# A change to a kernel

A Trainium2 kernel in Tile. Each change is traced through the code before it is run; then its result is given, and at the end why.

## The inputs

From the reference program:

~~~python
D_MODEL = 1024
BATCH = 1
SEQ = 128
DEPTH = 2
DEC_BATCH = 1
DEC_SEQ = 1024
PAST_LEN = 256
GRID_W = 64
N_MIXERS = 2
N_POOL_LAYERS = (DEPTH + 1) // 2
N_SSD_LAYERS = DEPTH // 2
POOL_WINDOWS = (2, 4, 8, 16)
POOL_GROUPS = len(POOL_WINDOWS)
POOL_CH = D_MODEL // POOL_GROUPS
D_INNER = 2 * D_MODEL
HEAD_DIM = 64
SSD_HEADS = D_INNER // HEAD_DIM
SSD_GROUPS = 8
HEADS_PER_GROUP = SSD_HEADS // SSD_GROUPS
D_STATE = 128
D_CONV = 4
CHUNK = 128
CONV_CH = D_INNER + 2 * SSD_GROUPS * D_STATE
IN_PROJ_COLS = D_INNER + CONV_CH + 2 * SSD_HEADS
NORM_GROUP = D_INNER // SSD_GROUPS
FFN_HIDDEN = -(-8 * D_MODEL // (3 * 256)) * 256
ALPHA = float((2 * DEPTH) ** 0.25)
BETA = float((8 * DEPTH) ** -0.25)
LN_EPS = 1e-5
RMS_EPS = 1e-5
kernel_name = "hybrid_pool_ssd_diffusion_step"
_drawn_inputs = setup_inputs
def setup_inputs(seed: int = 0) -> dict:
    key = jax.random.key(seed)
    ks = jax.random.split(key, 24)
    f32 = jnp.float32
    nrm = lambda k, shape, s: jax.random.normal(k, shape, f32) * s
    dt0 = jnp.exp(jax.random.uniform(ks[11], (N_SSD_LAYERS, 2, SSD_HEADS), f32, np.log(1e-3), np.log(1e-1)))
    return {
        "x_prompt": nrm(ks[0], (BATCH, SEQ, D_MODEL), 1.0),
        "x_sample": nrm(ks[1], (DEC_BATCH, DEC_SEQ, D_MODEL), 1.0),
        "c": nrm(ks[2], (DEC_BATCH, D_MODEL), 1.0),
        "state_ssm": nrm(ks[3], (DEC_BATCH, N_SSD_LAYERS, 2, SSD_HEADS, HEAD_DIM, D_STATE), 0.5),
        "c_ctx": nrm(ks[4], (D_MODEL,), 1.0),
        "w_ada": nrm(ks[5], (DEPTH, D_MODEL, 6 * D_MODEL), 0.5 * D_MODEL ** -0.5),
        "b_ada": nrm(ks[6], (DEPTH, 6 * D_MODEL), 0.02),
        "w_pool": nrm(ks[7], (N_POOL_LAYERS, POOL_GROUPS, POOL_CH, POOL_CH), BETA * POOL_CH ** -0.5),
        "pool_scale": 1.0 + nrm(ks[8], (N_POOL_LAYERS, D_MODEL), 0.02),
        "ssd_w_in": nrm(ks[9], (N_SSD_LAYERS, D_MODEL, IN_PROJ_COLS), D_MODEL ** -0.5),
        "ssd_conv_w": nrm(ks[10], (N_SSD_LAYERS, D_CONV, CONV_CH), D_CONV ** -0.5),
        "ssd_conv_b": nrm(ks[12], (N_SSD_LAYERS, CONV_CH), 0.02),
        "ssd_dt_bias": dt0 + jnp.log(-jnp.expm1(-dt0)),
        "ssd_a_log": jnp.log(jax.random.uniform(ks[13], (N_SSD_LAYERS, 2, SSD_HEADS), f32, 1.0, 16.0)),
        "ssd_d": 1.0 + nrm(ks[14], (N_SSD_LAYERS, SSD_HEADS), 0.02),
        "ssd_norm_w": 1.0 + nrm(ks[15], (N_SSD_LAYERS, D_INNER), 0.02),
        "ssd_w_out": nrm(ks[16], (N_SSD_LAYERS, D_INNER, D_MODEL), BETA * D_INNER ** -0.5),
        "ffn_w_in": nrm(ks[17], (DEPTH, D_MODEL, 2 * FFN_HIDDEN), D_MODEL ** -0.5),
        "ffn_w_out": nrm(ks[18], (DEPTH, FFN_HIDDEN, D_MODEL), BETA * FFN_HIDDEN ** -0.5),
        "ln1_g": 1.0 + nrm(ks[19], (DEPTH, D_MODEL), 0.02),
        "ln1_b": nrm(ks[20], (DEPTH, D_MODEL), 0.02),
        "ln2_g": 1.0 + nrm(ks[21], (DEPTH, D_MODEL), 0.02),
        "ln2_b": nrm(ks[22], (DEPTH, D_MODEL), 0.02),
    }
def setup_inputs(seed=0):
    import zlib
    import numpy as np
    out = dict(_drawn_inputs(seed))
    spreads = {}
    factors = {}
    for name, (base, spread) in spreads.items():
        noise = np.random.default_rng([zlib.crc32(name.encode()), seed]).standard_normal(out[name].shape)
        drawn = base * np.exp(spread * noise) if base else spread * noise
        out[name] = __import__('jax').numpy.asarray(drawn.astype(out[name].dtype))
    for name, factor in factors.items():
        out[name] = (out[name] * factor).astype(out[name].dtype)
    return out
~~~

## The kernel

This version passes the check below. Parts that the changes do not touch are left out, as marked.

~~~python
import itertools
from contextlib import ExitStack
import numpy as np
import concourse.bass as bass
import concourse.tile as tile
from concourse import mybir
from concourse.masks import make_identity
from concourse._compat import with_exitstack
F16 = mybir.dt.float16
BF16 = mybir.dt.bfloat16
F32 = mybir.dt.float32
I32 = mybir.dt.int32
AF = mybir.ActivationFunctionType
ALU = mybir.AluOpType
PSUM = bass.MemoryType.PSUM
DRAM = bass.MemoryType.DRAM
P = 128
DM = 1024
KD = DM // P
TS, TP = 1024, 128
NT = TS + TP
CW = 384
NCH = 3
HID = 2816
KH = HID // P
DI = 2048
NG = 8
ALPHA = float(4.0 ** 0.25)
EPS = 1e-5
GRID_W = 64
WINS = (2, 4, 8, 16)
SW = 256.0
SX = 16.0
INV = 1.0 / (SW * SX)
XW = 1158
PO = 1027
NCHK = 9
LN = 10
ZF = 16
NY = 4
YW = 1156
TMP = {"sg": 2, "sq": 2, "axl": 2, "axo": 2, "t": 2}
VOFF = 109568
VB = 26
ARENA = VOFF + VB * CW * 4
SEGS = [[(0, 384, 0)], [(0, 384, 0)], [(0, 256, 0), (256, 384, 1)]]
GW = [384, 384, 387]
GSEG = [[(0, 384, 0, 0)], [(0, 384, 0, 0)], [(0, 256, 0, 0), (256, 384, 1, 3)]]
# ... lines 49 to 62 left out
        def cnt(n):
            pos = np.arange(n)
            return np.clip(pos + right + 1, 0, n) - np.clip(pos - left, 0, n)
# ... lines 66 to 69 left out
def hybrid_kernel(ctx: ExitStack, tc: tile.TileContext, x_prompt, x_sample, c, state_ssm, c_ctx, w_ada, b_ada, w_pool,
# ... lines 71 to 74 left out
    mm = nc.tensor.matmul
    cst = ctx.enter_context(tc.tile_pool(name="cst", bufs=1))
    wp = ctx.enter_context(tc.tile_pool(name="wp", bufs=1))
    vp = ctx.enter_context(tc.tile_pool(name="vp", bufs=1))
    tp = ctx.enter_context(tc.tile_pool(name="tp", bufs=1))
    pp = ctx.enter_context(tc.tile_pool(name="pp", bufs=1, space=PSUM))
    dp = ctx.enter_context(tc.tile_pool(name="dp", bufs=1, space=DRAM))
    arena = vp.tile([P, ARENA // 4], F32, name="arena")
    weights = wp.tile([P, 10 * 1024], F32, name="weights")
    def view(off, shape, dt=F32, of=arena):
        n = int(np.prod(shape)) * (4 if dt == F32 else 2)
        n4 = (n + 3) // 4
        assert off % 4 == 0 and off + n <= of.shape[1] * 4, (off, shape)
        a = of[:, off // 4:off // 4 + n4]
        if dt != F32:
            a = a.bitcast(dt)
        if len(shape) > 1:
            names = "abcdef"[:len(shape)]
            a = a.rearrange(f"p ({' '.join(names)}) -> p {' '.join(names)}", **dict(zip(names[1:], shape[1:])))
        return a
    class Ring:
        def __init__(self, off, shape, dt, n):
            size = (int(np.prod(shape)) * (4 if dt == F32 else 2) + 3) // 4 * 4
            self.bufs = [view(off + i * size, shape, dt) for i in range(n)]
            self.end = off + n * size
            self.at = 0
        def __call__(self):
            self.at += 1
            return self.bufs[(self.at - 1) % len(self.bufs)]
    class Slots:
        def __init__(self, first, n):
            self.first, self.n, self.at = first, n, 0
        def __call__(self, shape, dt=F32, pair=False):
            if pair:
                self.at += self.at % 2
            off = (self.first + self.at % self.n) * 4096
            self.at += 1 + pair
            return view(off, shape, dt, weights)
    WS, WH = Slots(0, 4), Slots(4, 6)
    own = Slots(8, 2)
    uid = [0]
    def nm(s):
        uid[0] += 1
        return f"{s}_{uid[0]}"
    def tmp(tag, w=CW):
        return tp.tile([P, w], F32, tag=tag, bufs=TMP[tag], name=nm(tag))
    vfree, vheld = list(range(VB)), {}
    def vtile(shape=(CW,), dt=F32):
        slot = vfree.pop(0)
        a = view(VOFF + slot * CW * 4, shape, dt)
        vheld[id(a)] = a, slot
        return a
    def release(*tiles):
        for a in tiles:
            vfree.append(vheld.pop(id(a))[1])
    def htile():
        return vtile((2, CW), F16)
    def psum(tag, shape):
        return pp.tile(shape, F32, tag=tag, bufs=3 if tag == "mm" else 1, name=nm(tag))
    ident = cst.tile([P, P], F32, name="ident")
    make_identity(nc, ident)
    onesd = cst.tile([P, P], F32, name="onesd")
    nc.vector.memset(onesd, 1.0 / DM)
    eps = cst.tile([P, 1], F32, name="eps")
    nc.vector.memset(eps, EPS)
    def columns(parts, name):
        n = sum(x.shape[0] for x in parts)
        rows = tmp("sg", P)
        at = 0
        for x in parts:
            nc.sync.dma_start(rows[at:at + x.shape[0], :], x)
            at += x.shape[0]
        pt = psum("b0", [P, 512])
        nc.tensor.transpose(pt[:, :n], rows[:n, :], ident[:n, :n])
        out = cst.tile([P, n], F32, name=name)
        nc.vector.tensor_copy(out, pt[:, :n])
        return out
    def rowsof(x):
        return x.rearrange("l (r p) -> (l r) p", p=P)
    scT = cst.tile([P, KD, 32], F32, name="scT")
# ... lines 155 to 170 left out
    pm = psum("b1", [P, 512])
    mm(pm[:, :64], onesd, colB[:, 0:64], start=True, stop=True)
    pms = cst.tile([P, 8], F32, name="pms")
    nc.vector.tensor_reduce(out=pms, in_=pm[:, :64].rearrange("p (a k) -> p a k", k=8), axis=mybir.AxisListType.X,
                            op=ALU.add)
    for s in range(2):
        tg = cst.tile([P, 2, KD], F32, name=f"axg{s}")
        nc.vector.tensor_scalar(out=tg, in0=lng[s], scalar1=ALPHA, scalar2=None, op0=ALU.mult)
        tb = cst.tile([P, 2, KD], F32, name=f"axb{s}")
        mcol = pms[:, 4 * s + 2:4 * s + 4]
        nc.vector.tensor_tensor(out=tb, in0=lnb[s], in1=mcol.unsqueeze(2).to_broadcast([P, 2, KD]), op=ALU.subtract)
        nc.vector.tensor_scalar(out=tb, in0=tb, scalar1=ALPHA, scalar2=None, op0=ALU.mult)
        axg.append(tg)
        axb.append(tb)
    mod = [cst.tile([P, 6, KD, 2], F32, name=f"mod{l}") for l in range(2)]
    stage = [Slots(0, 8), Slots(8, 2), ("b2", "b4")]
    def ada(l, v):
        ps = psum(stage[2][v % 2], [P, 512])
        for kp in range(4):
            ws = stage[0]([2, DM], pair=True)
            nc.sync.dma_start(ws, w_ada[l, :, v * DM:(v + 1) * DM].rearrange("(j k p) n -> k p j n", j=2, p=P)[kp])
            for b in range(2):
                for j in range(2):
                    q = 2 * j + b
                    mm(ps[32 * q:32 * q + 32, :], scT[:, j * 4 + kp, :], ws[:, j, b * 512:(b + 1) * 512], start=kp == 0, stop=kp == 3)
            yield
        ev = stage[1]([512])
        nc.scalar.copy(ev, ps)
        pt = psum("b3", [P, 4, 2, 2, 32])
        for blk in range(4):
            nc.tensor.transpose(pt[:, blk], ev[:, blk * P:(blk + 1) * P], ident)
        for b in range(2):
            out = mod[l][:, v, 4 * b:4 * b + 4, :]
            bias = bada[:, l, v, 4 * b:4 * b + 4].unsqueeze(2).to_broadcast([P, 4, 2])
            nc.vector.tensor_tensor(out=out, in0=pt[:, :, 0, b, 0:2], in1=bias, op=ALU.add)
            nc.vector.tensor_tensor(out=out, in0=pt[:, :, 1, b, 0:2], in1=out, op=ALU.add)
        if v in (1, 4):
            nc.vector.tensor_scalar(out=mod[l][:, v], in0=mod[l][:, v], scalar1=1.0, scalar2=None, op0=ALU.add)
        yield
    def run(gen):
        for _ in gen:
            pass
    def run_some(gen, n):
        for _ in range(n):
            next(gen, None)
    def chain(*gens):
        for g_ in gens:
            yield from g_
    def bc2(col):
        return col.unsqueeze(2).to_broadcast([P, KD, 2])
    def mod_affine(l, s, nl, v):
        a = cst.tile([P, KD, 2], F32, name=nm("ma"))
        b = cst.tile([P, KD, 2], F32, name=nm("mb"))
        nc.vector.tensor_tensor(out=a, in0=mod[nl][:, v + 1], in1=bc2(lng[s][:, l]), op=ALU.mult)
        nc.vector.tensor_scalar(out=a, in0=a, scalar1=SX, scalar2=None, op0=ALU.mult)
        nc.vector.tensor_tensor(out=b, in0=mod[nl][:, v + 1], in1=bc2(lnb[s][:, l]), op=ALU.mult)
        nc.vector.tensor_tensor(out=b, in0=b, in1=mod[nl][:, v], op=ALU.add)
        nc.vector.tensor_scalar(out=b, in0=b, scalar1=SX, scalar2=None, op0=ALU.mult)
        return a, b
    def gate(l, v, mul=None, scale=INV):
        g = cst.tile([P, KD, 2], F32, name=nm("gate"))
        nc.vector.tensor_scalar(out=g, in0=mod[l][:, v], scalar1=scale, scalar2=None, op0=ALU.mult)
        if mul is not None:
            nc.vector.tensor_tensor(out=g, in0=g, in1=bc2(mul), op=ALU.mult)
        return g
    def load_w(src, cols=P, staged=False, wh=None):
        nk = src.shape[0] // P
        st = WS([8, P])
        nc.sync.dma_start(st[:, :nk, :cols], src.rearrange("(k p) n -> p k n", p=P))
        if wh is None:
            wh = WH([2, 8, P], F16)
        nc.scalar.activation(wh[:, 0, :nk, :cols], st[:, :nk, :cols], AF.Copy, scale=SW)
        nc.vector.scalar_tensor_tensor(out=wh[:, 1, :nk, :cols], in0=st[:, :nk, :cols], scalar=SW,
                                       in1=wh[:, 0, :nk, :cols], op0=ALU.mult, op1=ALU.subtract)
        return (wh, st) if staged else wh
    def product_steps(ps, whs, rhs, cols=P, done=None):
        nk = sum(n for _, n in whs)
        k = 0
        for wh, n in whs:
            for i in range(n):
                mm(ps, wh[:, 0, i, :cols], rhs(k, 0), start=k == 0, stop=False)
                mm(ps, wh[:, 0, i, :cols], rhs(k, 1), start=False, stop=False)
                mm(ps, wh[:, 1, i, :cols], rhs(k, 0), start=False, stop=k == nk - 1)
                k += 1
                if k == nk and done:
                    done()
                yield
    def product(ps, whs, rhs, cols=P):
        run(product_steps(ps, whs, rhs, cols))
    def weave(main, ns, filler, nf):
        due = 0.0
        for _ in main:
            due += nf / ns
            while due >= 0.999:
                due -= 1.0
                next(filler, None)
        run(filler)
    def ln_stats_add(st, m, cc, d):
        sd, sq = st["acc"][cc]
# ... lines 270 to 280 left out
    def new_stats(off):
        acc = [view(off + cc * 2 * CW * 4, [2, CW]) for cc in range(NCH)]
        return {"acc": [(a[:, 0], a[:, 1]) for a in acc], "first": {}}
    def ln_moments(st, cc):
        mean, var = st["acc"][cc]
        p1, p2 = psum("b0", [P, CW]), psum("b1", [P, CW])
        for i, ps in enumerate((p1, p2)):
            mm(ps, onesd, st["acc"][cc][i], start=True, stop=cc < NCH - 1)
            if cc == NCH - 1:
                mm(ps, onesd, st["last"][i], start=False, stop=True)
        nc.scalar.copy(mean, p1)
        nc.scalar.activation(var, p1, AF.Square)
        nc.vector.tensor_tensor(out=var, in0=p2, in1=var, op=ALU.subtract)
        nc.scalar.activation(var, var, AF.Sqrt, bias=eps)
        nc.vector.reciprocal(var, var)
    def spill(d, m, cc, l, s, ax_dst):
        ax = tmp("axo")
        nc.scalar.activation(ax, d, AF.Identity, scale=axg[s][:, l, m:m + 1], bias=axb[s][:, l, m:m + 1])
        nc.sync.dma_start(ax_dst[m, cc], ax)
        if dbg and (l, s) in dbg:
            o = tmp("axo")
            nc.scalar.activation(o, d, AF.Identity, scale=lng[s][:, l, m:m + 1], bias=lnb[s][:, l, m:m + 1])
            nc.sync.dma_start(dbg[l, s][m * P:(m + 1) * P, cc * CW:(cc + 1) * CW], o)
    def modulated(d, m, cc, affine, h):
        a, b = affine
        t = tmp("t")
        hh = h[m, cc] = htile()
        for s0, s1, q in SEGS[cc]:
            nc.scalar.activation(hh[:, 0, s0:s1], d[:, s0:s1], AF.Identity, scale=a[:, m, q:q + 1], bias=b[:, m, q:q + 1])
            if m % 2:
                nc.scalar.activation(t[:, s0:s1], d[:, s0:s1], AF.Identity, scale=a[:, m, q:q + 1], bias=b[:, m, q:q + 1])
            else:
                nc.vector.tensor_scalar(out=t[:, s0:s1], in0=d[:, s0:s1], scalar1=a[:, m, q:q + 1],
                                        scalar2=b[:, m, q:q + 1], op0=ALU.mult, op1=ALU.add)
        nc.vector.tensor_tensor(out=hh[:, 1], in0=t, in1=hh[:, 0], op=ALU.subtract)
    def ln_chunk(st, dt, cc, l, s, affine, ax_dst, h):
        ln_moments(st, cc)
        yield 0
        mean, rstd = st["acc"][cc]
        for m in range(KD):
            d = dt[m, cc]
            (nc.gpsimd if m % 2 else nc.vector).tensor_tensor(out=d, in0=d, in1=mean, op=ALU.subtract)
            nc.vector.tensor_tensor(out=d, in0=d, in1=rstd, op=ALU.mult)
            modulated(d, m, cc, affine, h)
            spill(d, m, cc, l, s, ax_dst)
            release(d)
            yield
    def ax_scratch(name):
        return dp.tile([KD, NCH, P, CW], F32, name=name)
    def residual(dt, st, m, cc, ps, g, ax_src, segs=None):
        axl = tmp("axl")
        nc.sync.dma_start(axl, ax_src[m, cc])
        d = dt[m, cc] = vtile()
        for s0, s1, q, off in segs or GSEG_PLAIN[cc]:
            nc.vector.scalar_tensor_tensor(out=d[:, s0:s1], in0=ps[:, s0 + off:s1 + off], scalar=g[:, m, q:q + 1],
                                           in1=axl[:, s0:s1], op0=ALU.mult, op1=ALU.add)
        ln_stats_add(st, m, cc, d)
    GSEG_PLAIN = [[(a, b, q, 0) for a, b, q in seg] for seg in SEGS]
    def first_block(units, gens):
        for cc in range(NCH):
            us = units(cc)
            gen, n = gens[cc] if cc < len(gens) else (iter(()), 0)
            per = -(-n // len(us))
            for u in us:
                if cc == NCH - 1:
                    u()
                run_some(gen, per)
                if cc < NCH - 1:
                    u()
            if cc + 1 >= len(gens) or gens[cc + 1][0] is not gen:
                run(gen)
    def by_chunks(products, ln, rate):
        gens = []
        for cc in range(NCH):
# ... lines 355 to 362 left out
        if len(gens) == NCH:
            run(gens.pop(0))
        return [(gens[0], LN), (gens[-1], LN)]
    def pair_src(l, j):
        return [ffn_w_in[l, :, c * HID + j * P:c * HID + (j + 1) * P] for c in range(2)]
    def pair_w(l, j):
        return [load_w(x) for x in pair_src(l, j)]
    ax = ax_scratch("ax0")
    h = {}
    xhl = view(0, [NCHK, 2, DM], F16)
    mxr = Ring(3 * 2 * CW * 2, [2, CW], F16, 4)
    hxr = Ring(mxr.end, [CW], F32, 4)
    PACC = hxr.end
# ... lines 376 to 378 left out
    bandp = view(78080, [4 * P], F16)
    zero16 = view(79104, [P], F16)
    wph = view(79360, [2, 4, 2, 256], F16)
    invb = view(87552, [4, NT])
    ninv = t_inv.shape[1] // 4
    invs = view(105984, [4, ninv])
    ident16 = view(109312, [P], F16)
    nc.vector.tensor_copy(ident16, ident)
    nc.vector.memset(zero16, 0.0)
    xv = {}
    for t in range(NCHK):
        nc.sync.dma_start(xt[t], x_sample[0, t * P:(t + 1) * P, :] if t < 8 else x_prompt[0])
    nc.sync.dma_start(invs.rearrange("p a b -> p (a b)"), t_inv.to_broadcast([P, 4 * ninv]))
    bands = []
    for src in (t_band, t_bandp):
        for c0 in range(0, src.shape[1], CW):
            bst = tmp(("axl", "axo", "sq", "t")[len(bands) % 4])
            c1 = min(c0 + CW, src.shape[1])
            nc.sync.dma_start(bst[:, :c1 - c0], src[:, c0:c1])
            bands.append(bst)
    for gi in range(4):
        rows = TS // GRID_W
        nc.gpsimd.tensor_tensor(out=invb[:, gi, :TS].rearrange("p (r c) -> p r c", r=rows),
                                in0=invs[:, gi, :rows].unsqueeze(2).to_broadcast([P, rows, GRID_W]),
                                in1=invs[:, gi, rows:rows + GRID_W].unsqueeze(1).to_broadcast([P, rows, GRID_W]),
                                op=ALU.mult)
        nc.gpsimd.tensor_copy(invb[:, gi, TS:], invs[:, gi, rows + GRID_W:])
    for t in range(NCHK):
        nc.scalar.activation(xhl[:, t, 0], xt[t], AF.Copy, scale=SX)
        nc.vector.scalar_tensor_tensor(out=xhl[:, t, 1], in0=xt[t], scalar=SX, in1=xhl[:, t, 0], op0=ALU.mult,
                                       op1=ALU.subtract)
    early = chain(ada(0, 0), ada(0, 1))
    for cc in range(NCH):
        for m in range(KD):
            ps = psum(("mm", "b0", "mm", "b1")[m % 4], [P, CW])
            for i in range(3):
                for hl in range(2):
                    mm(ps[:, i * P:(i + 1) * P], xhl[:, 3 * cc + i, hl, m * P:(m + 1) * P], ident16, start=hl == 0,
                       stop=hl == 1)
            xv[m, cc] = vtile()
            if m % 2:
                nc.vector.tensor_scalar(out=xv[m, cc], in0=ps, scalar1=1.0 / SX, scalar2=None, op0=ALU.mult)
            else:
                nc.scalar.activation(xv[m, cc], ps, AF.Copy, scale=1.0 / SX)
        run_some(early, 2)
    for dst, src, bsts in ((band, t_band, bands[:6]), (bandp, t_bandp, bands[6:])):
        for i, bst in enumerate(bsts):
            c1 = min((i + 1) * CW, src.shape[1])
            nc.vector.tensor_copy(dst[:, i * CW:c1], bst[:, :c1 - i * CW])
    run(early)
    wpst = stage[0]([4, 2, 256], pair=True)
    nc.sync.dma_start(wpst, w_pool[0].rearrange("g (k p) d -> p g k d", p=P))
    for gi in range(0, 4, 2):
        wst = wpst[:, gi:gi + 2]
        nc.scalar.activation(wph[:, 0, gi:gi + 2], wst, AF.Copy, scale=SW)
        nc.vector.scalar_tensor_tensor(out=wph[:, 1, gi:gi + 2], in0=wst, scalar=SW, in1=wph[:, 0, gi:gi + 2],
                                       op0=ALU.mult, op1=ALU.subtract)
    band_at = [0]
    for k in WINS:
        band_at.append(band_at[-1] + (k + 1) * GRID_W)
    def windows(cc):
        nr = 6 if cc < 2 else 4
        for m in range(KD):
            gi = m // 2
            k = WINS[gi]
            left, right = k // 2, k - 1 - k // 2
            ps = psum(f"b{m % 2}" if cc else "mm", [P, CW])
            mm(ps, zero16, xhl[:, 0, 0, 0:CW], start=True, stop=False)
            ops = []
            for t in range(8):
                r0, r1 = max(6 * cc, 2 * t - right), min(6 * cc + nr, 2 * t + 2 + left)
                if r0 >= r1:
                    continue
                rel = band_at[gi] + (r0 - 2 * t + right) * GRID_W
                for hl in range(2):
                    ops.append((ps[:, (r0 - 6 * cc) * GRID_W:(r1 - 6 * cc) * GRID_W],
                                xhl[:, t, hl, m * P:(m + 1) * P], band[:, rel:rel + (r1 - r0) * GRID_W]))
            if cc == 2:
                for hl in range(2):
                    ops.append((ps[:, 256:384], xhl[:, 8, hl, m * P:(m + 1) * P], bandp[:, gi * P:(gi + 1) * P]))
            for i, (out, a, b) in enumerate(ops):
                mm(out, a, b, start=False, stop=i == len(ops) - 1)
            nc.vector.tensor_tensor(out=wm[m, cc], in0=ps, in1=invb[:, gi, cc * CW:(cc + 1) * CW], op=ALU.mult)
    windows(0)
    for v in (2, 3, 4):
        run(ada(0, v))
    g_pool = gate(0, 2, pscale, INV / ALPHA)
    eps0 = cst.tile([P, 1], F32, name="eps0")
    nc.vector.memset(eps0, EPS / ALPHA ** 2)
    sh1, sc1 = mod[0][:, 0], mod[0][:, 1]
    stage[:] = WS, WS, ("b2", "b2")
    side = chain(ada(0, 5), *[ada(1, v) for v in range(6)])
    aff = mod_affine(0, 0, 0, 3)
    def pool_chunk(cc):
        early = cc == 0
        acc, mean, rstd = (view(PACC + (3 * cc + i) * CW * 4, [CW]) for i in range(3))
        if early:
            acc = vtile()
        for gi in range(4):
            mixed = []
            run_some(side, 1)
            for o in range(2):
                m = 2 * gi + o
                w = wm[m, cc]
                hx = tmp("sg") if early else hxr()
                for s0, s1, q in SEGS[cc]:
                    nc.scalar.activation(w[:, s0:s1], w[:, s0:s1], AF.Identity, scale=sc1[:, m, q:q + 1],
                                         bias=sh1[:, m, q:q + 1])
                    nc.vector.tensor_scalar(out=hx[:, s0:s1], in0=xv[m, cc][:, s0:s1], scalar1=sc1[:, m, q:q + 1],
                                            scalar2=sh1[:, m, q:q + 1], op0=ALU.mult, op1=ALU.add)
                (nc.gpsimd if m % 2 else nc.vector).tensor_tensor(out=w, in0=w, in1=hx, op=ALU.subtract)
                if early:
                    mx = tmp(("axl", "axo")[o])[:, :].bitcast(F16).rearrange("p (a b) -> p a b", a=2)
                else:
                    mx = mxr()
                nc.scalar.activation(mx[:, 0], w, AF.Copy, scale=SX)
                nc.vector.scalar_tensor_tensor(out=mx[:, 1], in0=w, scalar=SX, in1=mx[:, 0], op0=ALU.mult,
                                               op1=ALU.subtract)
                mixed.append(mx)
            for o in range(2):
                m = 2 * gi + o
                ps = psum("mm", [P, CW])
                ops = []
                for k2 in range(2):
                    for wl, xl in ((0, 0), (0, 1), (1, 0)):
                        ops.append((wph[:, wl, gi, k2, o * P:(o + 1) * P], mixed[k2][:, xl]))
                for i, (a, b) in enumerate(ops):
                    mm(ps, a, b, start=i == 0, stop=i == len(ops) - 1)
                d = xv[m, cc]
                for s0, s1, q in SEGS[cc]:
                    nc.vector.scalar_tensor_tensor(out=d[:, s0:s1], in0=ps[:, s0:s1], scalar=g_pool[:, m, q:q + 1],
# ... lines 510 to 513 left out
        p1 = psum("b0", [P, CW])
        mm(p1, onesd, acc, start=True, stop=True)
        if early:
            release(acc)
        nc.scalar.copy(mean, p1)
        p2 = psum("b1", [P, CW])
        for m in range(KD):
            d = xv[m, cc]
            nc.vector.tensor_tensor(out=d, in0=d, in1=mean, op=ALU.subtract)
            sq = tmp("sq")
            nc.scalar.activation(sq, d, AF.Square)
            if early:
                mm(p2, onesd, sq, start=m == 0, stop=m == KD - 1)
            elif m % 2:
                nc.vector.tensor_tensor(out=sq, in0=sq, in1=last, op=ALU.add)
                mm(p2, onesd, sq, start=m == 1, stop=m == KD - 1)
            last = sq
            yield
        nc.scalar.activation(rstd, p2, AF.Sqrt, bias=eps0)
        nc.vector.reciprocal(rstd, rstd)
        for i in range(KD + KD * early):
            m = i % KD
            d = xv[m, cc]
            if i < KD:
                nc.vector.tensor_tensor(out=d, in0=d, in1=rstd, op=ALU.mult)
                spill(d, m, cc, 0, 0, ax)
            if i >= KD * early:
                modulated(d, m, cc, aff, h)
                release(d)
            yield
    lead = pool_chunk(0)
    run_some(lead, 4)
    windows(1)
    windows(2)
    run(lead)
    ws0 = [pair_w(0, j) for j in range(3)]
    lead = [(pool_chunk(1), 21), (pool_chunk(2), 21)]
    if stop == "pool":
        for g_, _ in lead:
            run(g_)
        return
    TILE = 2 * CW * 2
    PARTS = ((0, 8), (8, 16), (16, KH))
    s_tmp = Ring(36 * TILE, [4, P], F32, 4)
    s_blk = Ring(s_tmp.end, [4, 2, 4, P], F16, 2)
    TB = VOFF - 18 * TILE
    ACC = VOFF - 6 * CW * 4
    assert s_blk.end <= TB
    def half_tile(i):
        return view(i * TILE, [2, CW], F16)
    HT = [[half_tile(i) for i in range(a, a + 4)] for a in (30, 16, 25, 20)]
    HB11, HB22 = [half_tile(i) for i in (0, 1, 11, 12)], [half_tile(i) for i in (2, 13, 14, 15)]
    HB21 = [half_tile(i) for i in (34, 35, 29, 24)]
    H2 = [half_tile(i) for i in range(3, 11)]
    FIRST = [view(i * TILE, [CW]) for i in range(20, 26)]
    WLAST = [view((18 + 2 * m) * TILE, [2, KH - PARTS[2][0], P], F16) for m in range(KD)]
    HLAST = {(j, cc): half_tile(3 * (j - PARTS[2][0]) + cc) for j in range(*PARTS[2]) for cc in range(NCH)}
    def ffn(l, h, ax_src, lead, ws, side, ln_of, final=None):
        w_in, w_out = ffn_w_in[l], ffn_w_out[l]
        by_half, by_turn = (slice(0, 4), slice(4, 8)), (slice(0, 8, 2), slice(1, 8, 2))
        n_first = len(ws)
        t_in, hold, spare = [], {}, []
        axs = [ax_src] + [ax_scratch(f"axh{l}{p}") for p in range(2)]
        def next_spare():
            spare.append(spare.pop(0))
            return spare[-1]
        def hrhs(cc):
            return lambda k, hl: h[k, cc][:, hl]
        def split(o, x):
            nc.scalar.copy(o[:, 0], x)
            nc.vector.tensor_tensor(out=o[:, 1], in0=x, in1=o[:, 0], op=ALU.subtract)
        def sums(out, b11, b12, b21, b22, eng):
            t1, t2, t3, t4 = (tmp(("axl", "axo")[i % 2]) for i in range(4))
            for i, (t, x, y) in enumerate(((t1, b12, b11), (t2, b22, t1), (t3, b22, b12), (t4, b21, t2))):
                eng.tensor_tensor(out=t, in0=x, in1=y, op=ALU.subtract)
                split(out[i], t)
        def stream_sums():
            for k in range(4):
                f = []
                for (kk, cc), tag in zip(((k, 0), (k, 1), (k + 4, 0), (k + 4, 1)), ("sq", "sq", "t", "t")):
                    x = tmp(tag)
                    nc.gpsimd.tensor_tensor(out=x, in0=h[kk, cc][:, 0], in1=h[kk, cc][:, 1], op=ALU.add)
                    f.append(x)
                t_in.append([view(TB + (17 - 4 * k - i) * TILE, [2, CW], F16) for i in range(4)])
                sums(t_in[k], *f, nc.vector)
                yield
        def store_hidden(j, cc, gate_, up, k):
# ... lines 601 to 609 left out
            elif cc <= j % 2:
                split(((HB11,), (HB21, HB22))[j % 2][cc][j % 8 // 2], val)
            pair = [(2 * (j // 2) + r, c) for r in range(2) for c in range(2)]
            if all(x in hold for x in pair):
                sums(HT[j % 8 // 2], *[hold.pop(x) for x in pair], nc.vector)
        def silu(x):
            sg = tmp("sg")
            nc.scalar.activation(sg, x, AF.Silu, scale=INV)
            return sg
        def unit_steps(j, cc, w):
            pg = psum("mm", [P, CW])
            product(pg, [(w[0], KD)], hrhs(cc))
            sg = silu(pg)
            yield
            pu = psum("mm", [P, CW])
            product(pu, [(w[1], KD)], hrhs(cc))
            store_hidden(j, cc, sg, pu, SX * INV)
        def unit(j, cc, w):
            run(unit_steps(j, cc, w))
        def strassen_w(src, halves):
            (w1, r1), (w2, r2) = [load_w(x, staged=True) for x in src]
            a11, a12, a21, a22 = [x[:, y] for x in (r1, r2) for y in halves]
            blk = s_blk()
            s1, s2, s3, s4 = (s_tmp() for _ in range(4))
            for i, (t, x, y, op) in enumerate(((s1, a21, a22, ALU.add), (s2, s1, a11, ALU.subtract),
                                               (s3, a11, a21, ALU.subtract), (s4, a12, s2, ALU.subtract))):
                nc.gpsimd.tensor_tensor(out=t, in0=x, in1=y, op=op)
                nc.scalar.activation(blk[:, i, 0], t, AF.Copy, scale=SW)
                nc.vector.scalar_tensor_tensor(out=blk[:, i, 1], in0=t, scalar=SW, in1=blk[:, i, 0], op0=ALU.mult,
                                               op1=ALU.subtract)
            return w1, w2, blk, (w1[:, :, halves[0]], w1[:, :, halves[1]], w2[:, :, halves[1]])
        banks = itertools.cycle(("b0", "b1"))
        def strassen(w, t_blk, b11, b21, b22, between):
            _, _, blk, (a11, a12, a22) = w
            def prod(ps, a, b, more=False):
                for k in range(4):
                    for i, (wl, xl) in enumerate(((0, 0), (0, 1), (1, 0))):
                        mm(ps, a[:, wl, k], b[k][:, xl], start=k + i == 0 and not more, stop=k == 3 and i == 2,
                           skip_group_check=more)
            def ts(i):
                return [row[i] for row in t_blk]
# ... lines 651 to 654 left out
            prod(y, blk[:, 0], ts(0))
            prod(x, blk[:, 1], ts(1), True)
            nc.scalar.copy(u2, x)
            prod(z, a12, b21)
            nc.vector.tensor_tensor(out=u1, in0=z, in1=u1, op=ALU.add)
            yield 0, 0, u1
            prod(x, blk[:, 2], ts(2), True)
            nc.scalar.copy(u3, x)
            between()
            prod(x, a22, ts(3), True)
            nc.vector.tensor_tensor(out=u3, in0=y, in1=u3, op=ALU.add)
            yield 1, 0, x
            yield 1, 1, u3
            prod(y, blk[:, 3], b22, True)
            nc.vector.tensor_tensor(out=u2, in0=y, in1=u2, op=ALU.add)
            yield 0, 1, u2
        class In:
            def __init__(self, j):
                self.j = j
            def weights(self):
                return strassen_w(pair_src(l, self.j), by_half)
            def chunk2(self, w):
                return unit_steps(self.j, 2, w)
            def chunks01(self, w, between):
                c = {}
                for r, cc, x in strassen(w, t_in, *([h[k + 4 * i, c_] for k in range(4)] for i, c_ in ((0, 0), (1, 0), (1, 1))),
                                         between):
                    c[r, cc] = silu(x) if r == 0 else x
                    if (1 - r, cc) in c:
                        store_hidden(self.j, cc, c[0, cc], c[1, cc], SX * INV)
        class Out:
            def __init__(self, p, m):
                self.p, self.m = p, m
            def weights(self):
                r0 = 8 * P * self.p
                return strassen_w([w_out[r0:r0 + 8 * P, m * P:(m + 1) * P] for m in (self.m, self.m + 1)], by_turn)
            def add(self, m, cc, c):
                x = next_spare()
                nc.sync.dma_start(x, axs[self.p][m, cc])
                for s0, s1, q in SEGS[cc]:
                    nc.vector.scalar_tensor_tensor(out=x[:, s0:s1], in0=c[:, s0:s1], scalar=gate_out[:, m, q:q + 1],
                                                   in1=x[:, s0:s1], op0=ALU.mult, op1=ALU.add)
                nc.sync.dma_start(axs[self.p + 1][m, cc], x)
            def chunk2(self, w):
                for r in range(2):
                    ps = psum("mm", [P, CW])
                    product(ps, [(w[r], 8)], lambda k, hl: H2[k][:, hl])
                    self.add(self.m + r, 2, ps)
                    yield
            def chunks01(self, w, between):
                for r, cc, x in strassen(w, HT, HB11, HB21, HB22, between):
                    self.add(self.m + r, cc, x)
# ... lines 707 to 713 left out
        def prepare():
            nxt.append(tasks[0].weights())
            yield
            yield from stream_sums()
        first_block(lambda cc: [lambda j=j: unit(j, cc, ws[j]) for j in range(n_first)], lead + [(prepare(), 6)])
        release(*[h[k, 1] for k in range(4)])
        held = [vtile() for _ in range(6)]
        spare += held + [view(TB + i * TILE, [CW]) for i in range(2)]
        gate_out = gate(l, 5)
        if l == 0:
            WH.n, WH.at = 4, 2
            stage[:] = own, own, ("b2", "b2")
        for i, task in enumerate(tasks):
            w = nxt.pop(0)
# ... lines 728 to 731 left out
            if isinstance(task, In):
                run_some(side, 1)
            if i == 0:
                run(direct)
                direct = tasks[1].chunk2(nxt[0])
                next(direct)
            task.chunks01(w, lambda: run(direct))
            if isinstance(task, In):
                run_some(side, 1)
            for m in range(KD)[2 * max(i - n_last, 0):2 * max(i - n_last + 1, 0)]:
                load_w(w_out[j0 * P:j1 * P, m * P:(m + 1) * P], wh=WLAST[m])
        run(side)
        release(*held, *[h[k, cc] for k in range(KD) for cc in range(NCH) if (cc, k // 4) != (1, 0)])
        dts, st = {}, new_stats(ACC) if ln_of else None
        def products(cc):
            for m in range(KD):
                ps = psum("mm", [P, CW])
                product(ps, [(WLAST[m], j1 - j0)], lambda k, hl: HLAST[j0 + k, cc][:, hl])
                if final:
                    final[0](m, cc, ps, gate_out, axs[2])
                else:
                    residual(dts, st, m, cc, ps, gate_out, axs[2])
                yield
        if final:
            for gen, _ in by_chunks(products, final[1], 1):
                run(gen)
            return
        return by_chunks(products, lambda cc: ln_of(st, dts, cc), 2)
    ax1 = ax_scratch("ax1")
    h1 = {}
    def ln_mid(st, dts, cc):
        if cc == 0:
            ln_mid.aff = mod_affine(0, 1, 1, 0)
        return ln_chunk(st, dts, cc, 0, 1, ln_mid.aff, ax1, h1)
    usr = dp.tile([NCHK, 64, 3 * 4 * P + P], BF16, name="usr")
    usl = dp.tile([NCHK, 64, 3, P], BF16, name="usl")
    def clear():
        zeros = own([208])
        nc.vector.memset(zeros, 0.0)
        for ci in range(NCHK):
            for hf in range(2):
                nc.sync.dma_start(usr[ci].rearrange("q s -> (q s)").rearrange("(a p s) -> a p s", a=2, p=P)[hf],
                                  zeros.bitcast(BF16))
            yield
    esc = dp.tile([NCHK, 64, P], F32, name="esc")
# ... lines 777 to 780 left out
    tri = cst.tile([P, 2, P], F32, name="tri")
# ... lines 782 to 786 left out
    dcol = cst.tile([P, 16], F32, name="dcol")
# ... lines 788 to 792 left out
    nw16 = cst.tile([P, 16], F32, name="nw16")
    nc.vector.tensor_scalar(out=nw16, in0=normw, scalar1=SX * INV / 2, scalar2=None, op0=ALU.mult)
    dtb = cst.tile([64, 2], F32, name="dtb")
    nc.sync.dma_start(dtb[:, 0:1], ssd_dt_bias[0].rearrange("d (h o) -> (d h) o", o=1))
    nc.sync.dma_start(dtb[:, 1:2], ssd_a_log[0].rearrange("d (h o) -> (d h) o", o=1))
    acol = cst.tile([64, 1], F32, name="acol")
    nc.scalar.activation(acol, dtb[:, 1:2], AF.Exp)
    nc.vector.tensor_scalar(out=acol, in0=acol, scalar1=-1.0, scalar2=None, op0=ALU.mult)
    lead = ffn(0, h, ax, lead, ws0, chain(side, clear()), ln_mid)
    WH.n = 6
    if stop == "ffn0":
        for g_, _ in lead:
            run(g_)
        return
    ax3 = ax_scratch("ax3")
    h2 = {}
    w_in = ssd_w_in[0]
    XB = XW * 4
# ... lines 811 to 814 left out
    for _ in range(4):
# ... lines 816 to 821 left out
    DT_AT = at
# ... lines 823 to 834 left out
    sgn, half = (rings["tri"].bufs[0][:, i] for i in range(2))
    nc.vector.tensor_tensor(out=sgn, in0=tri[:, 0], in1=tri[:, 1], op=ALU.subtract)
    nc.vector.tensor_tensor(out=half, in0=tri[:, 0], in1=tri[:, 1], op=ALU.add)
    nc.vector.tensor_scalar(out=half, in0=half, scalar1=0.5, scalar2=None, op0=ALU.mult)
# ... lines 839 to 851 left out
    def hrhs(cc):
        return lambda k, hl: h1[k, cc][:, hl]
    def dt_chunk(cc, w):
        ps = psum("mm", [64, CW])
        product(ps, [(w, KD)], hrhs(cc), cols=64)
        x, e, s, a, da, *uTs = (view(DT_AT + i * CW * 4, [CW])[:64] if i != 4 else view(DT_AT + i * CW * 4, [192]) for i in range(7))
        nc.scalar.activation(x, ps, AF.Identity, scale=INV, bias=dtb[:, 0:1])
        nc.scalar.activation(e, x, AF.Abs)
        nc.scalar.activation(e, e, AF.Exp, scale=-1.0)
# ... lines 861 to 888 left out
        mm(pe, onesd, da, start=True, stop=True)
# ... lines 890 to 900 left out
        rest, eT = (uT.rearrange("p (c i) -> p c i", c=3) for uT in uTs)
# ... lines 902 to 912 left out
    def raw_steps(r, cc, w):
        ps = psum("mm", [P, CW])
        def done():
            if cc < 2:
                nc.scalar.activation(r[:, 2 + cc * CW:2 + (cc + 1) * CW], ps, AF.Copy, scale=INV)
            else:
                nc.scalar.activation(r[:, 770:1026], ps[:, :256], AF.Copy, scale=INV)
                nc.scalar.activation(r[:, 1029:1157], ps[:, 256:], AF.Copy, scale=INV)
        return product_steps(ps, [(w, KD)], hrhs(cc), done=done)
    def conv(r, o, ct, a, b):
        nc.scalar.activation(o[:, a:b], r[:, a:b], AF.Identity, scale=convw[:, 0, ct:ct + 1], bias=convb[:, ct:ct + 1])
        for k in range(1, 4):
            nc.vector.scalar_tensor_tensor(out=o[:, a:b], in0=r[:, a + k:b + k], scalar=convw[:, k, ct:ct + 1],
                                           in1=o[:, a:b], op0=ALU.mult, op1=ALU.add)
        t = tmp("t", 388)[:, :b - a]
        nc.scalar.activation(t, o[:, a:b], AF.Tanh)
        nc.vector.scalar_tensor_tensor(out=o[:, a:b], in0=t, scalar=1.0, in1=o[:, a:b], op0=ALU.add, op1=ALU.mult)
    def conv3(r, o, ct):
        for cc in range(NCH):
            conv(r, o, ct, cut[cc], cut[cc + 1])
            yield
    def blocks(g):
        xp = xpair[g % 2]
        return [(DI + g * 256, 2 * g, xp[:, 0]), (DI + g * 256 + P, 2 * g + 1, xp[:, 1]), (2 * DI + g * P, 16 + g, bt),
                (2 * DI + DM + g * P, 24 + g, ct_)]
    def gap0(g):
        nc.gpsimd.memset(xpair[g % 2][:, :, 1024:1027], 0.0)
    def col(cidx):
        return cidx * P if cidx < 8 else PO
    def hd(t, g, cidx, d):
        return t[:, cidx, 32 * d + 4 * g:32 * d + 4 * g + 4].unsqueeze(2).to_broadcast([P, 4, 64])
    def r4(t):
        return t.rearrange("p (r q) -> p r q", r=4)
    def cached(g, d, o):
        s0 = tmp("axl", 256).rearrange("p (t n) -> p t n", t=2)
        nc.sync.dma_start(s0, state_ssm[0, 0, d, 4 * g:4 * g + 4].rearrange("(t h) p n -> (h p) t n", t=2))
        pt = psum("b0", [P, 2, P])
        for t in range(2):
            nc.tensor.transpose(pt[:, t], s0[:, t], ident)
        nc.scalar.copy(o, pt.rearrange("p t n -> p (t n)"))
    def final_state(g, d, fs):
        pt = psum(f"b{d}", [P, 2, P])
        for t in range(2):
            nc.tensor.transpose(pt[:, t], fs[:, t * P:(t + 1) * P], ident)
        fo = tmp("axo", 256).rearrange("p (t n) -> p t n", t=2)
        nc.scalar.copy(fo, pt)
        nc.sync.dma_start(new_state[0, 0, d, 4 * g:4 * g + 4].rearrange("(t h) p n -> (h p) t n", t=2), fo)
    def decayed(prev, g, cidx, d):
        pd = rings["pd"]()
        nc.gpsimd.tensor_tensor(out=r4(pd), in0=r4(prev), in1=hd(dec, g, cidx, d), op=ALU.mult)
        return pd
    def off(g, cidx, d, state, eb):
        o = col(cidx)
        po = psum("b4", [P, 2, P])
        for t in range(2):
            mm(po[:, t], state[:, t * P:(t + 1) * P], ct_[:, o:o + P], start=True, stop=True)
        tb = rings["tb"]()
        nc.vector.tensor_tensor(out=tb, in0=po, in1=eb, op=ALU.mult)
        return tb
    stf, nrm = rings["stf"](), rings["nrm"]()
    def load_eb(g, cidx, d):
        eb = rings["eb"]()
        src = esc[cidx].rearrange("(d g t e) i -> d g e t i", d=2, g=8, t=2)[d, g]
        for e in range(2):
            nc.sync.dma_start(eb[64 * e:64 * e + 64], src[e].unsqueeze(0).to_broadcast([64, 2, P]))
        return eb
# ... lines 979 to 982 left out
        def inside(o, qm, tok, tb):
            py = psum("b3", [P, 2, P])
            for t in range(2):
                for e in range(2):
                    r = 2 * t + e
                    mm(py[64 * e:64 * e + 64, t], tok[:, 64 * r:64 * r + 64], qm[:, r], start=True, stop=True)
            xc = xp[:, :, o:o + P]
            for t in range(2):
                nc.vector.scalar_tensor_tensor(out=xc[:, t], in0=xc[:, t], scalar=dcol[:, 2 * g + t:2 * g + t + 1],
                                               in1=py[:, t], op0=ALU.mult, op1=ALU.add)
            if tb is not None:
                nc.gpsimd.tensor_tensor(out=xc, in0=xc, in1=tb, op=ALU.add)
# ... lines 995 to 1056 left out
    def forward(g, cidx, prev):
        o = col(cidx)
        tb = off(g, cidx, 0, prev, load_eb(g, cidx, 0))
        xc = xpair[g % 2][:, :, o:o + P]
        nc.vector.tensor_tensor(out=xc, in0=xc, in1=tb, op=ALU.add)
        if cidx < 7:
            nc.gpsimd.tensor_tensor(out=stf[:, cidx], in0=stf[:, cidx], in1=decayed(prev, g, cidx, 0), op=ALU.add)
            return stf[:, cidx]
    def z_w(g):
        return [load_w(w_in[:, g * 256 + t * P:g * 256 + (t + 1) * P]) for t in range(2)]
    def z_steps(g, cc, ws, zs):
        for t in range(2):
            ps = psum("mm", [P, CW])
            def done():
                z = tmp(("sg", "axo")[cc % 2])
                nc.scalar.activation(z, ps, AF.Tanh, scale=INV / 2)
                nc.vector.scalar_tensor_tensor(out=z, in0=z, scalar=1.0, in1=ps, op0=ALU.add, op1=ALU.mult)
                zs.append(z)
            yield from product_steps(ps, [(ws[t], KD)], hrhs(cc), done=done)
    def z_all(g, zss):
        ws = z_w(g)
        for cc in range(NCH):
            yield from z_steps(g, cc, ws, zss[cc])
    def gated(g, cc, zs):
        xp = xpair[g % 2]
        for t in range(2):
            for s0, s1, q, go in GSEG[cc]:
                xc = xp[:, t, cc * CW + s0 + go:cc * CW + s1 + go]
                nc.vector.tensor_tensor(out=xc, in0=xc, in1=zs[t][:, s0:s1], op=ALU.mult)
# ... lines 1086 to 1088 left out
        for cc in range(NCH):
# ... lines 1090 to 1104 left out
        for _ in range(3):
# ... lines 1106 to 1109 left out
        for cc in range(NCH):
# ... lines 1111 to 1126 left out
    def part_steps(ps, q, cc, w, c0):
        a, b = cc * CW, cc * CW + GW[cc]
        for k in range(4):
            y = ybuf[2 * q + k // 2]
            for i, (wl, xl) in enumerate(((0, 0), (0, 1), (1, 0))):
                mm(ps[:, :b - a], w[:, wl, k, c0:c0 + P], y[:, k % 2, xl, a:b], start=k + i == 0, stop=k == 3 and i == 2)
            yield
    def part_w(q, m2):
        src = ssd_w_out[0][q * 512:(q + 1) * 512, m2 * 256:(m2 + 1) * 256]
        st = WS([4, 256])
        nc.sync.dma_start(st, src.rearrange("(k p) n -> p k n", p=P))
        wh = WH([2, 4, 256], F16)
        nc.scalar.activation(wh[:, 0], st, AF.Copy, scale=SW)
        nc.vector.scalar_tensor_tensor(out=wh[:, 1], in0=st, scalar=SW, in1=wh[:, 0], op0=ALU.mult, op1=ALU.subtract)
        return wh
# ... lines 1142 to 1161 left out
    def project_steps(bl):
        pieces = iter(())
        for i, (c0, ct, dst) in enumerate(bl):
            w = load_w(w_in[:, c0:c0 + P])
            for cc in range(NCH):
                for k, _ in enumerate(raw_steps(raws[i % 2], cc, w)):
                    if k % 3 == 0:
                        next(pieces, None)
                    yield
            if i == 1:
                pieces = chain(*[conv3(r, dst, ct) for r, (_, ct, dst) in zip(raws, bl[:2])])
        run(pieces)
# ... lines 1174 to 1176 left out
    def first_raw(i, cc):
        run(raw_steps(raws[i], cc, ws[i]))
        conv(raws[i], bl[i][2], bl[i][1], cut[cc], cut[cc + 1])
    first_block(lambda cc: [lambda: dt_chunk(cc, wdt)] + [lambda i=i: first_raw(i, cc) for i in range(4)], lead)
    gap0(0)
    def both(gen, other, n):
        for _ in gen:
            run_some(other, n)
            yield
    def finish(g, zss):
        state = stf[:, 7]
        pieces = conv3(raws[0], bt, bl[2][1]) if g + 1 < NG else iter(())
        for cidx in range(8):
            state = forward(g, cidx, state)
            next(pieces, None)
            if cidx % 3 == 2 or cidx == 7:
                gated(g, cidx // 3, zss[cidx // 3])
            if cidx == 7 and g + 1 < NG:
                run(conv3(raws[1], ct_, bl[3][1]))
            yield
    nb = 37
    after = iter(())
# ... lines 1199 to 1212 left out
        after = norm(g)
# ... lines 1214 to 1217 left out
    def last_part(cc):
        for m in range(KD):
            ps = psum({3: "b3", 4: "b4"}.get(m, "mm") if cc == 0 else "mm", [P, 387])
            run(part_steps(ps, 3, cc, ws[m // 2], (m % 2) * P))
            residual(dts, st, m, cc, ps, g1s, ax_at[0], segs=GSEG[cc])
            yield
    lead = by_chunks(last_part, lambda cc: ln_chunk(st, dts, cc, 1, 0, aff3, ax3, h2), 1)
    if stop == "ssd":
        for g_, _ in lead:
# ... lines 1227 to 1273 left out
    ffn(1, h2, ax3, lead, [pair_w(1, j) for j in range(3)], iter(()), None, (final, normalised))
_INS = ['x_prompt', 'x_sample', 'c', 'state_ssm', 'c_ctx', 'w_ada', 'b_ada', 'w_pool', 'pool_scale', 'ssd_w_in',
        'ssd_conv_w', 'ssd_conv_b', 'ssd_dt_bias', 'ssd_a_log', 'ssd_d', 'ssd_norm_w', 'ssd_w_out', 'ffn_w_in',
        'ffn_w_out', 'ln1_g', 'ln1_b', 'ln2_g', 'ln2_b']
_OUTS = [((1, 128, 1024), 'float32'), ((1, 1024, 1024), 'float32'), ((1, 1, 2, 32, 64, 128), 'float32')]
def kernel(**inputs):
# ... lines 1280 to 1283 left out
    for name in _INS:
        a = np.ascontiguousarray(inputs[name])
        arrays[f"in_{name}_dram"] = a
        args.append(nc.dram_tensor(f"in_{name}_dram", a.shape, mybir.dt.from_np(a.dtype), kind="ExternalInput").ap())
    for name, a in zip(("band", "bandp", "inv"), _tables()):
        arrays[f"t_{name}_dram"] = a
        args.append(nc.dram_tensor(f"t_{name}_dram", a.shape, mybir.dt.from_np(a.dtype), kind="ExternalInput").ap())
    for i, (shape, dtype) in enumerate(_OUTS):
        dt = mybir.dt.from_np(np.dtype(dtype))
        args.append(nc.dram_tensor(f"out_{i}_dram", shape, dt, kind="ExternalOutput").ap())
# ... lines 1294 to 1298 left out
~~~

## The check

Each version is built for the chip and then run in the instruction-level simulator with its race detector on. The run must end, and the outputs must be finite and agree with the reference within bounds. A version can fail by a data race, a semaphore race, a deadlock, NaN or inf, wrong values, a read of memory that it has not written, or a refusal by the build. The simulator fills memory that was never written with NaN and refuses most reads of bytes that still belong to an earlier tile. Tile gives a tile its slot at its first write; tiles of one tag take their slots in the order in which the code first writes them, while other ready work may be reordered; a deadlock over slots is found when the kernel is built.

## Change 1, to the kernel above

~~~diff
--- before.py
+++ after.py
@@ -407,7 +407,6 @@
         nc.scalar.activation(xhl[:, t, 0], xt[t], AF.Copy, scale=SX)
         nc.vector.scalar_tensor_tensor(out=xhl[:, t, 1], in0=xt[t], scalar=SX, in1=xhl[:, t, 0], op0=ALU.mult,
                                        op1=ALU.subtract)
-    early = chain(ada(0, 0), ada(0, 1))
     for cc in range(NCH):
         for m in range(KD):
             ps = psum(("mm", "b0", "mm", "b1")[m % 4], [P, CW])
@@ -420,19 +419,10 @@
                 nc.vector.tensor_scalar(out=xv[m, cc], in0=ps, scalar1=1.0 / SX, scalar2=None, op0=ALU.mult)
             else:
                 nc.scalar.activation(xv[m, cc], ps, AF.Copy, scale=1.0 / SX)
-        run_some(early, 2)
     for dst, src, bsts in ((band, t_band, bands[:6]), (bandp, t_bandp, bands[6:])):
         for i, bst in enumerate(bsts):
             c1 = min((i + 1) * CW, src.shape[1])
             nc.vector.tensor_copy(dst[:, i * CW:c1], bst[:, :c1 - i * CW])
-    run(early)
-    wpst = stage[0]([4, 2, 256], pair=True)
-    nc.sync.dma_start(wpst, w_pool[0].rearrange("g (k p) d -> p g k d", p=P))
-    for gi in range(0, 4, 2):
-        wst = wpst[:, gi:gi + 2]
-        nc.scalar.activation(wph[:, 0, gi:gi + 2], wst, AF.Copy, scale=SW)
-        nc.vector.scalar_tensor_tensor(out=wph[:, 1, gi:gi + 2], in0=wst, scalar=SW, in1=wph[:, 0, gi:gi + 2],
-                                       op0=ALU.mult, op1=ALU.subtract)
     band_at = [0]
     for k in WINS:
         band_at.append(band_at[-1] + (k + 1) * GRID_W)
@@ -442,8 +432,8 @@
             gi = m // 2
             k = WINS[gi]
             left, right = k // 2, k - 1 - k // 2
-            ps = psum(f"b{m % 2}" if cc else "mm", [P, CW])
-            mm(ps, zero16, xhl[:, 0, 0, 0:CW], start=True, stop=False)
+            ps = psum(f"b{m % 2}" if cc == 1 else "mm", [P, CW])
+            tc.keep_in_program_order(mm(ps, zero16, xhl[:, 0, 0, 0:CW], start=True, stop=False))
             ops = []
             for t in range(8):
                 r0, r1 = max(6 * cc, 2 * t - right), min(6 * cc + nr, 2 * t + 2 + left)
@@ -459,16 +449,25 @@
             for i, (out, a, b) in enumerate(ops):
                 mm(out, a, b, start=False, stop=i == len(ops) - 1)
             nc.vector.tensor_tensor(out=wm[m, cc], in0=ps, in1=invb[:, gi, cc * CW:(cc + 1) * CW], op=ALU.mult)
-    windows(0)
-    for v in (2, 3, 4):
-        run(ada(0, v))
+            yield
+    def beside(gen, other, n):
+        for _ in gen:
+            run_some(other, n)
+        run(other)
+    beside(chain(ada(0, 0), ada(0, 1)), windows(0), 1)
+    wpst = stage[0]([4, 2, 256], pair=True)
+    nc.sync.dma_start(wpst, w_pool[0].rearrange("g (k p) d -> p g k d", p=P))
+    for gi in range(0, 4, 2):
+        wst = wpst[:, gi:gi + 2]
+        nc.scalar.activation(wph[:, 0, gi:gi + 2], wst, AF.Copy, scale=SW)
+        nc.vector.scalar_tensor_tensor(out=wph[:, 1, gi:gi + 2], in0=wst, scalar=SW, in1=wph[:, 0, gi:gi + 2],
+                                       op0=ALU.mult, op1=ALU.subtract)
+    beside(ada(0, 2), windows(1), 2)
     g_pool = gate(0, 2, pscale, INV / ALPHA)
     eps0 = cst.tile([P, 1], F32, name="eps0")
     nc.vector.memset(eps0, EPS / ALPHA ** 2)
     sh1, sc1 = mod[0][:, 0], mod[0][:, 1]
-    stage[:] = WS, WS, ("b2", "b2")
     side = chain(ada(0, 5), *[ada(1, v) for v in range(6)])
-    aff = mod_affine(0, 0, 0, 3)
     def pool_chunk(cc):
         early = cc == 0
         acc, mean, rstd = (view(PACC + (3 * cc + i) * CW * 4, [CW]) for i in range(3))
@@ -476,7 +475,7 @@
             acc = vtile()
         for gi in range(4):
             mixed = []
-            run_some(side, 1)
+            run_some(side, 0 if early else 1)
             for o in range(2):
                 m = 2 * gi + o
                 w = wm[m, cc]
@@ -541,12 +540,20 @@
                 modulated(d, m, cc, aff, h)
                 release(d)
             yield
-    lead = pool_chunk(0)
-    run_some(lead, 4)
-    windows(1)
-    windows(2)
+    lead, rest = pool_chunk(0), chain(ada(0, 3), ada(0, 4))
+    for _ in range(4):
+        run_some(rest, 1)
+        run_some(lead, 1)
+    win = windows(2)
+    for _ in range(KD):
+        run_some(rest, 1)
+        run_some(lead, 1)
+        run_some(win, 1)
+    run(rest)
+    stage[:] = WS, WS, ("b2", "b2")
+    aff = mod_affine(0, 0, 0, 3)
+    ws0 = [pair_w(0, j) for j in range(3)]
     run(lead)
-    ws0 = [pair_w(0, j) for j in range(3)]
     lead = [(pool_chunk(1), 21), (pool_chunk(2), 21)]
     if stop == "pool":
         for g_, _ in lead:
~~~

### Trace

1. The diff, in order.
 - `early` and its `run_some(early, 2)` go; the transposing loop (tags `mm`, `b0`, `b1`) runs alone.
 - The `wpst` load and `wph` conversion move after `windows(0)`.
 - `windows` becomes a generator with one yield per `m`; only cc 1 uses `b0`/`b1`, while cc 0 and 2 use `mm`. Its zeroing matmul is wrapped in `tc.keep_in_program_order`.
 - `beside` weaves `ada(0,0)`, `ada(0,1)` with `windows(0)`, then `ada(0,2)` with `windows(1)`.
 - `stage[:] = WS, WS, ...` and `aff` move below the new weave.
 - `side` is not advanced by the early chunk.
 - `ada(0,3)`, `ada(0,4)` are woven with `pool_chunk(0)`, and `windows(2)` with the later steps of that chunk; `ws0` is loaded before `run(lead)`.

2. `tc.keep_in_program_order` receives what `mm` returns. The definition is not printed, so whether the builder has it is not settled here, and the verdict does not rest on it.

3. Does `beside` finish both generators? `ada` yields four times for `kp` and once at the end, so two give 10 trips against 8 window steps. `ada(0,2)` gives 5 trips of 2, which covers 8. `run(other)` takes up any remainder.

4. Are the modulation columns ready? `sh1`, `sc1` need `ada(0,0)` and `ada(0,1)`, both ended by the first `beside`. `g_pool` needs `mod[0][:, 2]`, ended by the second. `aff` reads `mod[0]` 3 and 4, after `run(rest)`. `aff` is first used inside `modulated`, at `i >= KD * early`, that is i = 8, which lies in `run(lead)`. The name is bound by then.

5. Is `mod[0][:, 5]` complete at `gate(l, 5)`? `side` now starts in `pool_chunk(1)`. Chunks 1 and 2 each advance it 4 times, 8 steps in all, and `ada(0,5)` takes 5. Both chunks end inside `first_block` before `gate_out`. The remaining `ada(1, v)` end at `run(side)` at the latest, ahead of `ln_mid`.

6. Weight slots. `stage[0]` is slots 0 to 7 and `stage[1]` slots 8 and 9. `ada(0,3)` and `ada(0,4)` still use these, and `run(rest)` precedes `ws0`, which takes the six `WH` slots 4 to 9. `side` starts only after `stage` becomes `WS`, slots 0 to 3, and moves to `own`, slots 8 and 9, only after `first_block`, where `ws0` is last used, so it cannot overwrite `ws0` before its last use. Pair allocation keeps offsets even, so the last pair is 6 and 7 (or 2 and 3).

7. PSUM. Tags `mm` ×3 and `b0` to `b4` make eight banks. During the last weave `p2` holds `b1` over eight trips, `ada` uses `b4` or `b2` and `b3`, and `windows(2)` uses `mm`. In chunk 0, `p1` in `b0` is copied out at once. No tag is requested by an interleaved part while an unfinished part holds its only slot.

8. `wph` moves later: bytes 79360 to 87552 of the arena. `bandp` ends at 79104, `zero16` at 79360, and `invb` begins at 87552. `pool_chunk(0)` reads `wph` after the move, so its writes come first.

9. The moved reads: `windows(2)` reads `xhl`. Does anything write `xhl`'s bytes before that now? `xhl=view(0, [NCHK, 2, DM], F16)` fills bytes 0 to 36864, with 4096 per `t` and 2048 per `hl`.
 - `mxr` starts at 3·2·384·2 = 4608 with 4 × 1536, ending at 10752.
 - `hxr` is 4 × 1536, ending at 16896, so `PACC` = 16896.
 These lie over `xhl` by design, and the order of the code is what separates the uses.

10. For cc = 0, `mx` is in `axl`/`axo`, `hx` in `sg` and `acc` in a `vtile`, so the first four steps leave `xhl` alone. `mean` is the view at PACC + 1536 = 18432 to 19968, and `rstd` is 19968 to 21504.

11. When is `mean` written? Before the change, `run_some(lead, 4)` ran the four `gi` trips, then all windows ran, and only `run(lead)` reached `nc.scalar.copy(mean, p1)`. The `gi` yield is in omitted lines, but the count 21 given for chunks 1 and 2 (4 + 8 + 8 yields and the ending call) agrees with one per `gi`. After the change, four `lead` steps run first. In the second loop, trip 0 runs `lead` step 5, which writes `mean`, and only then window step m = 0.

12. Which `xhl` values are under `mean`? `t` = 4 spans 16384 to 20480, with `hl` = 1 at 18432 to 20480. One `m` takes 256 bytes, so 1536 bytes cover `t` = 4, `hl` = 1, `m` 0 to 5.

13. Does `windows(2)` read them? With cc = 2, `r0 = max(12, 8 - right)` and `r1 = min(16, 10 + left)` for t = 4.
 - Trip m = 0, k = 2, left 1: r1 = 11, skipped.
 - m = 2, k = 4, left 2: r1 = 12, r0 = 12, skipped.
 - m = 4 and 5, k = 8, left 4, right 3: r0 = 12, r1 = 14, so the product is issued.
 - m = 6 and 7, k = 16: read, but at 19968 to 20480, under `rstd`, which is written only at `lead` step 13, inside `run(lead)`. Those remain intact.
 So m = 4 and 5 read bytes 19456 to 19968, which have held `mean` for tokens 256 to 383 since trip 0.

14. Could the order be rescued? Both are regions of the one tile `arena`, and the tracked dependencies follow code order: the write of `mean` is earlier, so the read takes the new bytes. This is neither a race nor a read of a retired tile, because the bytes are written in the same tile.

15. What do the bytes mean? Each fp32 mean becomes two fp16 values. The low half is mantissa noise, and about 1 in 32 such patterns has all exponent bits set, which is inf or NaN. There are 128 low halves across m = 4 and 5, so about four are expected, and none at all has a chance near (31/32)^128, about 2 %. They enter as the stationary operand; the Trainium skill says the product is `lhsT.T @ rhs`, so each such column makes its output channel non-finite. `wm[m, 2]` then carries it into `pool_chunk(2)`, and its sums over channels spread it. If none occurs, the rest are large wrong values.

16. Ranking: the overwritten low part of `xhl` at t = 4 is certain on every schedule. It should show first as NaN or inf in the window sums for m = 4 and 5, with finite wrong values as the less likely form. The unseen `keep_in_program_order` leaves a small chance of a refusal by the build. The forecast is a failure by NaN or inf.

Verdict before the run: it produces NaN or inf (chance of passing: 4 in 100).

### Result

The version produced NaN or inf.

~~~text
NonfiniteError: the PE array's copy of I-956's weights has 384 nan elements, 2.34375%
~~~

## Trying a fix

Steps 11 to 13 and 15 found this fault. The 384 elements, 2.34375% of 128 by 128, are three whole columns; I-956 is likely a `windows(2)` matmul at m = 4 or 5. `mean` needs bytes outside `xhl`; `acc`'s tile suffices, being dead after `p1`.

~~~diff
--- before.py
+++ after.py
@@ -473,5 +473,5 @@
         acc, mean, rstd = (view(PACC + (3 * cc + i) * CW * 4, [CW]) for i in range(3))
         if early:
-            acc = vtile()
+            acc = mean = vtile()
         for gi in range(4):
             mixed = []
@@ -513,6 +513,4 @@
         p1 = psum("b0", [P, CW])
         mm(p1, onesd, acc, start=True, stop=True)
-        if early:
-            release(acc)
         nc.scalar.copy(mean, p1)
         p2 = psum("b1", [P, CW])
@@ -529,4 +527,6 @@
             last = sq
             yield
+        if early:
+            release(mean)
         nc.scalar.activation(rstd, p2, AF.Sqrt, bias=eps0)
         nc.vector.reciprocal(rstd, rstd)
~~~

Chunk 0's mean now overwrites its own summed input after the matmul read it, so `xhl` stays whole through `windows(2)`; `rstd` is still written after the eighth window. The slot is held eight steps longer: 25 of 26 in use, freed before the first `htile()`. No new space is needed. What remains is a use of `acc` in left-out lines or a fault that the NaN hid. Chance of passing: 88 in 100.

The patched version passed the check.

The pass confirms that moving chunk 0's `mean` off `xhl` cures the fault; which load I-956 was stays unproven, and the patched version was not run on a chip. The weave stays whole; one slot stays held for eight `lead` steps more. "`mean` needs bytes outside `xhl`" is too strong: writing it after the last window would serve. A second `vtile()` would serve as well. No run tested the hunks alone.

## Why change 1 failed

The deciding rule comes from the code: where regions of one tile are reused, a reader must be issued before the bytes' next owner writes them, since tracked dependencies follow code order. In the original kernel, `windows(2)` ahead of `run(lead)` protected `xhl`. A chip would compute from the same overwritten bytes; not run.

The trace in hindsight. Steps 11 to 13 decided it. The byte sums, the r0 and r1 values and the 21-step count hold on recount.

Step 16 is false in one place: "should show first as NaN or inf in the window sums". The message names the PE array's copy of the weights, one stage earlier.

Step 11 took the unseen yield per `gi` from the count 21; both runs agree with it, but neither settles it. Its "then all windows ran" holds for `windows(1)` and `windows(2)` only: `windows(0)` had already run before `lead` was made, which changes nothing in the argument. Step 2's doubt is settled as far as the build: `tc.keep_in_program_order` built and ran, and the patched version keeps it.

To carry over. When a generator is interleaved with another that reuses arena bytes, find the step at which the new owner first writes them, and check that every step of the old reader that reads those bytes comes before it in code order, as `mean` and `xhl` show here.
